# Two-layer hybrid: delta-rule recurrence, forget-gated attention, and SwiGLU over 256 tokens

A Trainium2 kernel in Tile, and a series of changes to it. Each change is traced through the code, then its result is given.

The kernel runs 256 tokens of width 2048 through a chunked recurrent layer, a gated attention layer, SwiGLU blocks and a final norm. `Stream` loads weights by DMA on the sync queue, and the large products run on the tensor engine over pairs of high and low `F32R` halves. Smaller work is written as Python generators such as `prepare`, `solve`, `merge`, `chain` and `forget`. `tick` advances them in turn while the kernel is traced, and the set `done` helps to fix the order in which their instructions are written. The tile framework derives waits on the chip from the recorded reads and writes of each pool tile. Background results go through `take`, which draws `bg` tiles from the four-slot PSUM pool `psb`.

## The inputs

The reference program's inputs, by name, type and shape:

~~~text
x: float32 [1, 256, 2048]
a_norm_g: float32 [1, 2048]
a_mix: float32 [1, 6, 2048]
a_w_rkv: float32 [1, 3, 2048, 2048]
a_w0: float32 [1, 2048]
a_w1: float32 [1, 2048, 96]
a_w2: float32 [1, 96, 2048]
a_a0: float32 [1, 2048]
a_a1: float32 [1, 2048, 96]
a_a2: float32 [1, 96, 2048]
a_g1: float32 [1, 2048, 256]
a_g2: float32 [1, 256, 2048]
a_k_k: float32 [1, 2048]
a_k_a: float32 [1, 2048]
a_r_k: float32 [1, 32, 64]
a_lnx_g: float32 [1, 2048]
a_lnx_b: float32 [1, 2048]
a_w_o: float32 [1, 2048, 2048]
b_norm_g: float32 [1, 2048]
b_w_in: float32 [1, 2048, 8288]
b_b_f: float32 [1, 32]
b_qn_g: float32 [1, 64]
b_kn_g: float32 [1, 64]
b_on_g: float32 [1, 2048]
b_w_o: float32 [1, 2048, 2048]
f_norm_g: float32 [2, 2048]
f_w_gu: float32 [2, 2048, 11264]
f_w_d: float32 [2, 5632, 2048]
final_g: float32 [2048]
~~~

## The kernel

This version passes the check below. Parts that the changes do not touch are left out, as marked.

~~~python
from collections import deque
from contextlib import ExitStack
import concourse.bass as bass
import concourse.tile as tile
from concourse import mybir
from concourse._compat import with_exitstack
F32 = mybir.dt.float32
F32R = mybir.dt.float32r
BF16 = mybir.dt.bfloat16
AF = mybir.ActivationFunctionType
ALU = mybir.AluOpType
AX = mybir.AxisListType
PSUM = bass.MemoryType.PSUM
DRAM = bass.MemoryType.DRAM
P = 128
T = 256
D = 2048
KT = D // P
H = 32
N = 64
C = 64
FF = 5632
NG = FF // 512
LORA = 96
GLORA = 256
NEG_HALF_EXP = -0.5 * 0.6065306597126334
A_GATE = 3
MASKED = -1.0e30
POW = 6
C_ID, C_TRI, C_IND, C_M, C_E, C_B8, C_LANE, C_I8, C_CAUSAL, C_END = 0, 128, 256, 258, 386, 450, 482, 486, 550, 678
A_OUT = [(0, 1, 0), (0, 2, 1), (0, 2, 2), (1, 1, 0), (0, 2, 3)] + [(2, 1, n) for n in range(4)] + [(3, 1, n) for n in range(4)]
# ... lines 32 to 51 left out
class Stream:
    NS = 3
    NW = 7
    def __init__(self, tc, ctx, plan, limit):
# ... lines 56 to 58 left out
        self.stage = ctx.enter_context(tc.tile_pool(name="stage", bufs=self.NS))
        self.wp = ctx.enter_context(tc.tile_pool(name="wp", bufs=self.NW))
        self.psm = ctx.enter_context(tc.tile_pool(name="psm", bufs=4, space=PSUM))
        self.psb = ctx.enter_context(tc.tile_pool(name="psb", bufs=4, space=PSUM))
# ... lines 63 to 76 left out
    def deepen(self, pool):
        self.extra, self.turn = pool, -1
    def add(self, gen):
        self.pend.append(gen)
    def tick(self):
        while self.pend and len(self.act) < self.limit:
            self.act.append(self.pend.popleft())
        for gen in list(self.act):
            if next(gen, "end") == "end":
                self.act.remove(gen)
    def until(self, cond):
        n = 0
        while not cond():
            self.tick()
            n += 1
            assert n < 5000, "no progress"
    def take(self):
        while self.avail == 0:
            yield
        self.avail -= 1
        return self.psb.tile([P, 512], F32, name="bg")
    def give(self, n=1):
        self.avail += n
    def _load(self, upto):
        while self.loaded <= min(upto, len(self.pieces) - 1):
            load, k0, cnt, n, rows = self.pieces[self.loaded]
            st = self.stage.tile([P, 1024], F32, name="st")
            load(self.nc.sync, st[:, : cnt * n].rearrange("p (k n) -> p k n", n=n), k0, cnt)
            self.raw[self.loaded] = st
            self.loaded += 1
    def _ensure(self, p):
        nc = self.nc
        last = min(p + self.NW - 1 + 2 * (self.extra is not None), len(self.blocks) - 1)
        while self.halved <= last:
# ... lines 111 to 117 left out
            hi = pool.tile([P, 512], F32R, name="wh")
            lo = pool.tile([P, 512], F32R, name="wl")
# ... lines 120 to 127 left out
    def gemm(self, name, lhs, ready=None):
# ... lines 129 to 132 left out
        ps = [self.psm.tile([P, 512], F32, name="mm") for _ in range(2)]
# ... lines 134 to 149 left out
def columns(w, r0, c0, n):
    def load(eng, dst, k0, cnt):
        r = r0 + k0 * P
        src = w[r : r + cnt * P, c0 : c0 + n].rearrange("(k p) n -> p k n", p=P)
        eng.dma_start(dst, src)
    return load
def lora_rows(w2, bias, c0):
    def load(eng, dst, k0, cnt):
        eng.dma_start(dst[:LORA, 0, :], w2[:, c0 : c0 + 512])
        eng.dma_start(dst[LORA : LORA + 1, 0, :], bias[None, c0 : c0 + 512])
    return load
@with_exitstack
def hybrid_kernel(ctx, tc, const, x, a_norm_g, a_mix, a_w_rkv, a_w0, a_w1, a_w2, a_a0, a_a1, a_a2,
# ... lines 163 to 168 left out
    def gate_plan(g):
        return (f"g2{g}", columns(a_g2[0], 0, g * 512, 512), GLORA, 512)
# ... lines 171 to 180 left out
    def ff_plan(l):
        p = []
        for n in range(NG):
            p.append((f"gate{l}{n}", columns(f_w_gu[l], 0, n * 512, 512), D, 512))
            p.append((f"up{l}{n}", columns(f_w_gu[l], 0, FF + n * 512, 512), D, 512))
        return p + [(f"down{l}{n}", columns(f_w_d[l], 0, n * 512, 512), FF, 512) for n in range(4)]
# ... lines 187 to 193 left out
    S = Stream(tc, ctx, plan, 4)
    mm = nc.tensor.matmul
    big = ctx.enter_context(tc.tile_pool(name="big", bufs=1))
    small = ctx.enter_context(tc.tile_pool(name="small", bufs=1))
    junk = ctx.enter_context(tc.tile_pool(name="junk", bufs=1))
    dram = ctx.enter_context(tc.tile_pool(name="dram", bufs=1, space=DRAM))
    def xcols():
        return [big.tile([P, 2, 512], F32, name=f"x{g}") for g in range(4)]
    def pair(tag):
        return [big.tile([P, KT, T], F32R, name=f"{tag}{i}") for i in range(2)]
    X = xcols()
# ... lines 205 to 207 left out
    cst = small.tile([P, C_END], F32, name="cst")
    nc.scalar.dma_start(cst[:, :], const)
    ident = cst[:, C_ID : C_ID + P]
    pw = small.tile([P, 8], F32, name="pw")
    nc.vector.memset(pw[:, :], -0.5)
    one = small.tile([P, 1], F32, name="one")
    nc.vector.memset(one[:, :], 1.0)
    gcol = small.tile([P, 176], F32, name="gcol")
    ss = small.tile([P, 2, 4], F32, name="ss")
    rst = small.tile([P, 2], F32, name="rst")
    rsh = small.tile([P, 2], F32, name="rsh")
    done = set()
    def now(gen):
        try:
            while True:
                next(gen)
        except StopIteration as e:
            return e.value
    def stats(g, both=False):
        for t in range(2):
            jk = junk.tile([P, 512], BF16, name=f"jk{t}")
            if both and t:
                nc.vector.scalar_tensor_tensor(
                    jk[:, :], X[g][:, t, :], 1.0, X[g][:, t, :], op0=ALU.mult, op1=ALU.mult, accum_out=ss[:, t, g : g + 1]
                )
                continue
            nc.scalar.activation(jk[:, :], X[g][:, t, :], AF.Square, accum_out=ss[:, t, g : g + 1])
    def finish_stats():
        nc.vector.tensor_reduce(rst[:, :], ss[:, :, :], AX.X, ALU.add)
        nc.vector.tensor_scalar(rst[:, :], rst[:, :], 1.0 / D, 1e-6, op0=ALU.mult, op1=ALU.add)
        nc.gpsimd.tensor_tensor(rst[:, :], rst[:, :], pw[:, 0:2], op=ALU.pow)
    def split_scaled(dst, kt, cols, src, scale):
        nc.scalar.activation(dst[0][:, kt, cols], src, AF.Copy, scale=scale)
        nc.vector.scalar_tensor_tensor(
            dst[1][:, kt, cols], src, scale, dst[0][:, kt, cols].bitcast(F32),
            op0=ALU.mult, op1=ALU.subtract,
        )
    def spread(src, dst, g, goff, key):
        for j in range(2):
            tp = yield from S.take()
# ... lines 248 to 260 left out
    def add_residual(ps, g):
        for t in range(2):
            nc.vector.tensor_tensor(X[g][:, t, :], ps[t][:, :], X[g][:, t, :], op=ALU.add)
    def has(key, kt):
        return (key, kt) in done
    def lhs_of(halves):
        return lambda kt: (halves[0][:, kt, :], halves[1][:, kt, :])
    G_MIX, G_A, G_F, G_B, G_ON = 0, 96, 112, 144, 160
    with ExitStack() as actx:
        a1 = actx.enter_context(tc.tile_pool(name="a1", bufs=1))
        rv = actx.enter_context(tc.tile_pool(name="rv", bufs=2))
        vdram = dram.tile([T, D], F32, name="vdram")
        loraw = {}
        with ExitStack() as bctx:
            st = bctx.enter_context(tc.tile_pool(name="st1", bufs=1))
            rot = bctx.enter_context(tc.tile_pool(name="rot", bufs=4))
            lw = bctx.enter_context(tc.tile_pool(name="lw", bufs=2))
            gr = st.tile([P, 2, P], F32, name="gr")
# ... lines 279 to 291 left out
            hT = st.tile([P, KT, T + 1], F32, name="hT")
            xx = st.tile([P, KT, T], F32, name="xx")
            nc.vector.memset(hT[:, :, 0:1], 0.0)
            xk, xv = pair("xa"), pair("xb")
            def xm(i, kt, hi, lo):
                f = rot.tile([P, T], F32, name="xmf")
                c = G_MIX + 16 * i + kt
                nc.vector.scalar_tensor_tensor(
                    f[:, :], xx[:, kt, :], gcol[:, c : c + 1], hT[:, kt, 1 : T + 1], op0=ALU.mult, op1=ALU.add
                )
                nc.scalar.copy(hi, f[:, :])
                nc.vector.tensor_tensor(lo, f[:, :], hi.bitcast(F32), op=ALU.subtract)
            def begin():
                dg = st.tile([P, 2, P], F32, name="dg")
# ... lines 306 to 323 left out
            def mixed(i, dst, key):
                for kt in range(KT):
                    xm(i, kt, dst[0][:, kt, :], dst[1][:, kt, :])
                    done.add((key, kt))
                    yield
            def lora(name, w1, m, i, evac):
# ... lines 330 to 333 left out
                for kt in range(KT):
                    if kt % per == 0:
                        r = lw.tile([P, per, m], F32, name="lr")
                        nc.sync.dma_start(r[:, :, :], w1[kt * P : (kt + per) * P, :].rearrange("(k p) n -> p k n", p=P))
                        lh = lw.tile([P, per, m], F32R, name="lh")
                        ll = lw.tile([P, per, m], F32R, name="ll")
# ... lines 340 to 344 left out
                    hi = rot.tile([P, T], F32R, name="xlh")
                    lo = rot.tile([P, T], F32R, name="xll")
# ... lines 347 to 358 left out
            def halves(name, rows, src, func=None):
                hi = a1.tile([P, T], F32R, name=name + "h")
                lo = a1.tile([P, T], F32R, name=name + "l")
                f = rot.tile([P, T], F32, name="xmf")
                nc.scalar.activation(f[0:rows, :], src, func or AF.Copy)
                nc.scalar.copy(hi[0:rows, :], f[0:rows, :])
                nc.vector.tensor_tensor(lo[0:rows, :], f[0:rows, :], hi[0:rows, :].bitcast(F32), op=ALU.subtract)
                nc.scalar.copy(hi[rows : rows + 1, :], one[rows : rows + 1, 0:1].broadcast_to([1, T]))
                nc.vector.tensor_scalar(lo[rows : rows + 1, :], one[rows : rows + 1, 0:1].broadcast_to([1, T]), 0.0, None, op0=ALU.mult)
                loraw[name] = (hi, lo)
            def gate_halves(ps):
                hi = a1.tile([P, 2, T], F32R, name="gh")
                lo = a1.tile([P, 2, T], F32R, name="gl")
                for b in range(2):
                    f = rot.tile([P, T], F32, name="xmf")
                    nc.scalar.activation(f[:, :], ps[:, b * T : (b + 1) * T], AF.Tanh, scale=0.5)
                    nc.vector.tensor_scalar(f[:, :], f[:, :], 0.5, 0.5, op0=ALU.mult, op1=ALU.add)
                    nc.scalar.copy(hi[:, b, :], f[:, :])
                    nc.vector.tensor_tensor(lo[:, b, :], f[:, :], hi[:, b, :].bitcast(F32), op=ALU.subtract)
                loraw["g"] = (hi, lo)
            def early():
                yield from mixed(2, xv, "xv")
                yield from lora("w", a_w1[0], LORA, 3, lambda ps: halves("w", LORA, ps[0:LORA, 0:T], AF.Tanh))
                yield from lora("a", a_a1[0], LORA, 4, lambda ps: halves("a", LORA, ps[0:LORA, 0:T]))
                yield from lora("g", a_g1[0], GLORA, 5, gate_halves)
                done.add(("lora", 0))
# ... lines 385 to 388 left out
            K = None
            ps = S.gemm("k0", lhs_of(xk), ready=lambda kt: has("xk", kt))
            S.until(lambda: not S.act and not S.pend)
            K = xcols()
            def keep_k(ps, g):
                for t in range(2):
                    nc.scalar.copy(K[g][:, t, :], ps[t][:, :])
            keep_k(ps, 0)
            S.add(early())
# ... lines 398 to 401 left out
            for g in range(4):
                ps = S.gemm(f"v{g}", lhs_of(xv), ready=lambda kt: has("xv", kt))
                for t in range(2):
                    vt = rv.tile([P, 512], F32, name="rv")
                    nc.scalar.copy(vt[:, :], ps[t][:, :])
                    nc.sync.dma_start(vdram[t * P : (t + 1) * P, g * 512 : (g + 1) * 512], vt[:, :])
            S.until(lambda: not S.act and not S.pend)
        with ExitStack() as bctx:
            g1 = bctx.enter_context(tc.tile_pool(name="sg", bufs=1))
            u1 = bctx.enter_context(tc.tile_pool(name="u1", bufs=1))
            u2 = bctx.enter_context(tc.tile_pool(name="u2", bufs=2))
            u3 = bctx.enter_context(tc.tile_pool(name="u3", bufs=3))
            u4 = bctx.enter_context(tc.tile_pool(name="u4", bufs=4))
            ring = [big.tile([P, 4, 8, P], F32, name=f"xb{i}") for i in range(2)]
# ... lines 416 to 420 left out
            def bc(v, g, name):
                t_ = g1.tile([P, 512], F32, name=name)
                nc.sync.dma_start(t_[:, :], v[g * 512 : (g + 1) * 512].partition_broadcast(P))
                return t_
            h4 = lambda ap: ap.rearrange("p (h n) -> p h n", n=N)
            flat = lambda a: a[:, :, :].rearrange("p h n -> p (h n)")
            order = [(g, t) for g in range(4) for t in range(2)]
            half = [slice(0, C), slice(C, P)]
            hsl = [slice(h * N, h * N + N) for h in range(8)]
            def wait(*keys):
                while not all(k in done for k in keys):
                    yield
            def prepare():
                for i, (g, t) in enumerate(order):
                    yield from wait(("r", g))
                    tw, ta = wat[g][0][t], wat[g][1][t]
                    vk, va, vr = vec[g][:3]
                    k = K[g][:, t, :]
                    r = rts[g][t]
                    ps = yield from S.take()
                    pc = yield from S.take()
                    mm(ps[:, :], cst[:, C_TRI : C_TRI + P], tw[:, :], start=True, stop=True)
                    for h in range(8):
                        mm(pc[0:C, 2 * h : 2 * h + 2], tw[:, hsl[h]], cst[:, C_IND : C_IND + 2], start=True, stop=True)
                    kk = u1.tile([P, 512], F32, name="kk")
                    nc.vector.tensor_tensor(kk[:, :], k, vk[:, :], op=ALU.mult)
                    sq = u1.tile([P, 512], F32, name="rr")
                    nc.scalar.activation(sq[:, :], kk[:, :], AF.Square)
                    yield
                    yield
                    yield
                    WW = u1.tile([P, 2, 512], F32, name="WW")
                    W, Wp = WW[:, 0, :], WW[:, 1, :]
                    Wi = u1.tile([P, 512], F32, name="Wi")
                    wc = u3.tile([P, 8], F32, name="wc")
                    nc.vector.tensor_tensor(Wp, ps[:, :], tw[:, :], op=ALU.subtract)
                    nc.scalar.activation(W, ps[:, :], AF.Exp)
                    nc.scalar.activation(Wi[:, :], ps[:, :], AF.Exp, scale=-1.0)
                    for c in range(2):
                        nc.scalar.activation(wc[half[c], :], pc[0:C, c : 16 + c : 2], AF.Exp)
                    S.give(2)
                    n8 = u1.tile([P, 8], F32, name="n8")
                    nc.vector.tensor_reduce(n8[:, :], h4(sq[:, :]), AX.X, ALU.add)
                    nc.vector.tensor_scalar(n8[:, :], n8[:, :], 1e-24, None, op0=ALU.max)
                    nc.gpsimd.tensor_tensor(n8[:, :], n8[:, :], pw[:, :], op=ALU.pow)
                    yield
                    yield
                    yield
                    nc.scalar.activation(Wp, Wp, AF.Exp)
                    k2 = u1.tile([P, 512], F32, name="k2")
                    nc.vector.scalar_tensor_tensor(k2[:, :], ta[:, :], -1.0, va[:, :], op0=ALU.add, op1=ALU.mult)
# ... lines 472 to 475 left out
                    rr = u1.tile([P, 512], F32, name="rr")
                    bon = u3.tile([P, 8], F32, name="bon")
# ... lines 478 to 492 left out
                    if i >= 2:
                        yield from wait(("chain", i - 2))
                    kb, far, M = kbs[i % 2], fars[i % 2], Ms[i % 2]
                    units[i] = dict(kb=kb, far=far, wc=wc, bon=bon, M=M)
                    for c in range(2):
                        nc.vector.scalar_tensor_tensor(
                            kb[half[1 - c], c, :], kk[half[c], :], 0.5, Wi[half[c], :], op0=ALU.mult, op1=ALU.mult
                        )
                    for j in range(2):
                        tp = yield from S.take()
                        for p in range(4):
                            nc.tensor.transpose(tp[:, p * P : (p + 1) * P], WW[:, j, p * P : (p + 1) * P], ident)
                        if j == 0:
                            for c in range(2):
                                nc.vector.tensor_tensor(kb[half[c], c, :], k2[half[c], :], Wi[half[c], :], op=ALU.mult)
                        tpv = tp[:, :].rearrange("f (p c t) -> f p c t", p=4, c=2)
                        for c in range(2):
                            for q in range(2):
                                dst = far[half[1 - c]].rearrange("f (p j) n -> f p j n", j=2)[:, :, q, j * C : (j + 1) * C]
                                nc.scalar.copy(dst, tpv[half[q], :, c, :])
                        S.give()
                    fkb = u1.tile([P, 8, P], F32, name="WW")
                    for c in range(2):
                        tk = yield from S.take()
                        for p in range(4):
                            nc.tensor.transpose(tk[:, p * P : (p + 1) * P], kb[:, c, p * P : (p + 1) * P], ident)
                        yield
                        tkv = tk[:, :].rearrange("f (p t) -> f p t", p=4)
                        for q in range(2):
                            dst = fkb[half[1 - c]].rearrange("f (p j) n -> f p j n", j=2)[:, :, q, :]
                            nc.scalar.copy(dst, tkv[half[q], :, :])
                        S.give()
                    yield
                    for c in range(2):
                        us = half[1 - c]
                        for b in range(2):
                            pm = yield from S.take()
                            for h in range(4):
                                mm(pm[:, h * P : (h + 1) * P], fkb[us, b * 4 + h, :], far[us, b * 4 + h, :], start=True, stop=True)
                            yield
                            nc.vector.tensor_tensor(
                                M[:, c * 8 + b * 4 : c * 8 + b * 4 + 4, :], pm[:, :].rearrange("p (h n) -> p h n", n=P),
                                cst[:, C_M : C_M + P].unsqueeze(1).broadcast_to([P, 4, P]), op=ALU.mult,
                            )
                            S.give()
                    done.add(("prep", i))
            where = [(2, 0), (3, 0), (0, 1), (1, 1)]
            quad = [slice(32 * q, 32 * q + 32) for q in range(4)]
            def solve():
                for i in range(8):
# ... lines 543 to 546 left out
                    M = u["M"]
                    Dg, Ti, Tt = [u2.tile([P, 8, 32], F32, name=n) for n in ("Dg", "Ti", "Tt")]
                    u["blocks"] = Dg, Ti, Tt
                    for q, c in where:
                        o = C + 32 * (q % 2)
                        nc.scalar.copy(Dg[quad[q], :, :], M[quad[q], c * 8 : c * 8 + 8, o : o + 32])
                    yield
                    Xs = u1.tile([P, 8, 32], F32, name="Xb")
                    E = u1.tile([P, 4, 8, 8], F32, name="E")
                    A8, T8, pr = E[:, 0], E[:, 1], E[:, 2]
                    nc.vector.tensor_tensor(
                        Xs[:, :, :], Dg[:, :, :], cst[:, C_B8 : C_B8 + 32].unsqueeze(1).broadcast_to([P, 8, 32]), op=ALU.mult
                    )
                    nc.vector.transpose(Ti[:, :, :], Xs[:, :, :].rearrange("p h (b t) -> p t h b", t=8))
                    nc.vector.tensor_reduce(A8, Ti[:, :, :].rearrange("p t (g s) -> p t s g", s=8), AX.X, ALU.add)
                    nc.gpsimd.tensor_copy(T8, cst[:, C_I8 : C_I8 + 64].rearrange("p (a b) -> p a b", b=8))
                    yield
                    for r in range(1, 8):
# ... lines 565 to 570 left out
                    nc.vector.tensor_tensor(
                        Xs[:, :, :].rearrange("p j (b t) -> p j b t", t=8),
                        T8.rearrange("p t j -> p j t").unsqueeze(2).broadcast_to([P, 8, 4, 8]),
                        cst[:, C_LANE : C_LANE + 4].unsqueeze(1).unsqueeze(3).broadcast_to([P, 8, 4, 8]), op=ALU.mult,
                    )
                    nc.vector.transpose(Ti[:, :, :].rearrange("p h (b j) -> p j h b", j=8), Xs[:, :, :])
                    nc.vector.transpose(flat(Tt), flat(Ti))
                    done.add(("solved", i))
            def merge():
                TTs = [u1.tile([P, 8, N], F32, name=f"TT{i}") for i in range(2)]
                for t_ in TTs:
                    nc.gpsimd.memset(t_[:, :, 0:32], 0.0)
                for i in range(8):
# ... lines 584 to 588 left out
                    Xs = u1.tile([P, 8, 32], F32, name="Xs")
                    for e in range(2):
                        E = u1.tile([P, 8, 32], F32, name="El")
# ... lines 592 to 623 left out
                    TT = u["TT"] = TTs[i % 2]
# ... lines 625 to 629 left out
                    for h in range(8):
                        for c in range(2):
                            q = 2 * (1 - c)
                            mm(px[quad[q], 256 + h * 32 : 288 + h * 32], Xs[quad[q + 1], h, :], Tt[quad[q + 1], h, :], start=True, stop=True, tile_position=(32 * q + 32, 32 * q))
                    for c in range(2):
                        us = half[1 - c]
                        nc.scalar.copy(M[us, c * 8 : c * 8 + 8, C : 2 * C], far[us, :, C : 2 * C])
                    for q in (0, 2):
                        nc.scalar.copy(TT[quad[q], :, 32:N], px[quad[q], 256:512].rearrange("p (h n) -> p h n", n=32))
                    S.give()
                    done.add(("inv", i))
            def values(g, t, c):
                a, b = u2.tile([P, 512], F32, name="sv"), u4.tile([P, 512], F32, name="vu")
                r0 = t * P + c * C
                for d in (a, b):
                    nc.sync.dma_start(d[half[c], :], vdram[r0 : r0 + C, g * 512 : g * 512 + 512])
                return a, b
            def chain():
                nxt = values(0, 0, 0)
                for i, (g, t) in enumerate(order):
                    u = units.get(i)
                    if t == 0:
                        nc.gpsimd.memset(nxt[0][half[1], :], 0.0)
                    yield from wait(("inv", i))
                    u = units[i]
                    M, far, kb, TT, wc, bon = [u[n] for n in ("M", "far", "kb", "TT", "wc", "bon")]
                    if i >= 2:
                        yield from wait(("post", i - 2))
                        yield
                    Y = u2.tile([P, 512], F32, name="Y")
                    vus = []
                    for c in range(2):
                        first = t == 0 and c == 0
                        last = t == 1 and c == 1
                        vs, us = half[c], half[1 - c]
                        sv, vu = nxt
                        vus.append(vu)
                        if c == 0:
                            nxt = values(g, t, 1)
                        elif i < 7:
                            if i:
                                yield from wait(("gated", i - 1))
                            nxt = values(*order[i + 1], 0)
                        pb = yield from S.take()
                        for h, hs in enumerate(hsl):
                            mm(pb[us, hs], M[:, c * 8 + h, C : 2 * C], sv[:, hs], start=True, stop=True)
                            if not first:
                                mm(pb[vs, hs], far[us, h, 0:C], sv[us, hs], start=h == 0, stop=False)
                        yield
                        yield
                        nc.scalar.copy(vu[us, :], pb[us, :])
                        pu = yield from S.take()
                        for h, hs in enumerate(hsl):
                            mm(pu[us, hs], TT[us, h, :], vu[us, hs], start=True, stop=True)
                        yield
                        nc.scalar.copy(vu[us, :], pu[us, :])
                        for h, hs in enumerate(hsl):
                            if not last:
                                mm(pu[vs, hs], kb[:, c, hs], vu[:, hs], start=True, stop=True)
                        for h, hs in enumerate(hsl):
                            mm(pb[vs, hs], M[:, c * 8 + h, 0:C], vu[:, hs], start=first, stop=first or h == 7)
                        if not last:
                            new = nxt[0][vs, :]
                            w = wc[vs, :].unsqueeze(2).broadcast_to([C, 8, N])
                            if first:
                                nc.vector.tensor_tensor(h4(new), h4(pu[vs, :]), w, op=ALU.mult)
                            else:
                                nc.vector.tensor_tensor(new, pu[vs, :], sv[us, :], op=ALU.add)
                                nc.vector.tensor_tensor(h4(new), h4(new), w, op=ALU.mult)
                        nc.scalar.copy(Y[vs, :], pb[vs, :])
                        S.give(2)
                        yield
# ... lines 702 to 704 left out
            def post(i, g, t, Y, vus, bon):
# ... lines 706 to 708 left out
                m8 = u1.tile([P, 8], F32, name="m8")
# ... lines 710 to 715 left out
                y2 = u1.tile([P, 512], F32, name="Bs")
                r8 = u1.tile([P, 8], F32, name="r8")
                for h, hs in enumerate(hsl):
                    nc.scalar.activation(y2[:, hs], Y[:, hs], AF.Square, bias=m8[:, h : h + 1], accum_out=r8[:, h : h + 1])
                yield
                nc.vector.tensor_scalar(r8[:, :], r8[:, :], 1.0 / N, 64e-5, op0=ALU.mult, op1=ALU.add)
# ... lines 722 to 748 left out
                if t == 0:
                    yield from wait(("elem", g, 1))
                    yF[g] = big.tile([P, 4, T], F32, name=f"x{g}")
# ... lines 752 to 754 left out
            def halve(yT):
                for kt in range(KT):
                    g, j = divmod(kt, 4)
                    yield from wait(("post", 2 * g + 1))
                    src = yF[g][:, j, :]
                    nc.scalar.copy(yT[0][:, kt, :], src)
                    nc.vector.tensor_tensor(yT[1][:, kt, :], src, yT[0][:, kt, :].bitcast(F32), op=ALU.subtract)
                    done.add(("y", kt))
                    yield
# ... lines 764 to 768 left out
            def gate(g):
                if g:
                    S.until(lambda: ("gated", 2 * g - 1) in done)
                vec[g] += [bc(v, g, nm) for v, nm in ((a_lnx_g[0], "vg"), (a_lnx_b[0], "vb"))]
                ps = S.gemm(f"g2{g}", lambda kt: (loraw["g"][0][:, kt, :], loraw["g"][1][:, kt, :]))
                gts[g] = []
                for t in range(2):
                    a = g1.tile([P, 512], F32, name=f"gt{t}")
                    nc.scalar.copy(a[:, :], ps[t][:, :])
                    gts[g].append(a)
                done.add(("g2", g))
            for g in range(4):
# ... lines 781 to 784 left out
                for t in range(2):
                    a = rv.tile([P, 512], F32, name="rv")
# ... lines 787 to 792 left out
                for t in range(2):
                    a = g1.tile([P, 512], F32, name=f"tw{t}")
# ... lines 795 to 799 left out
                for t in range(2):
                    a = g1.tile([P, 512], F32, name=f"ta{t}")
# ... lines 802 to 810 left out
            for i, (g, m, n) in enumerate(A_OUT):
# ... lines 812 to 815 left out
                if X[n] is None:
# ... lines 817 to 819 left out
                    X[n] = big.tile([P, 2, 512], F32, name=f"x{slot}")
# ... lines 821 to 830 left out
    def swiglu(l, fx, finish):
        with ExitStack() as fctx:
            fp = fctx.enter_context(tc.tile_pool(name=f"ff{l}", bufs=3))
            hp = fctx.enter_context(tc.tile_pool(name=f"fh{l}", bufs=1))
            ha = pair("xa")
            hb = [hp.tile([P, 28, T], F32R, name=f"hb{i}") for i in range(2)]
            def at(i, k):
                return (ha[i], k) if k < KT else (hb[i], k - KT)
            def turn(n, t, h):
                tp = yield from S.take()
                for j in range(4):
                    nc.tensor.transpose(tp[:, j * P : (j + 1) * P], h[:, j * P : (j + 1) * P], ident)
                yield
                src = tp[:, :].rearrange("p (k n) -> p k n", n=P)
                hi, lo = [b[:, k : k + 4, t * P : (t + 1) * P] for b, k in (at(0, 4 * n), at(1, 4 * n))]
                nc.scalar.copy(hi, src)
                nc.vector.tensor_tensor(lo, src, hi.bitcast(F32), op=ALU.subtract)
                S.give()
                done.add((f"h{l}", n, t))
                yield
            def lhs(k):
                (a, i), (b, j) = at(0, k), at(1, k)
                return a[:, i, :], b[:, j, :]
            for n in range(NG):
                ps = S.gemm(f"gate{l}{n}", lhs_of(fx), ready=lambda kt: has(f"f{l}", kt))
                sg = []
                for t in range(2):
                    a = fp.tile([P, 512], F32, name="silu")
                    nc.scalar.activation(a[:, :], ps[t][:, :], AF.Silu, scale=rst[:, t : t + 1])
                    sg.append(a)
                ps = S.gemm(f"up{l}{n}", lhs_of(fx))
                for t in range(2):
                    h = fp.tile([P, 512], F32, name="hid")
# ... lines 864 to 866 left out
                    S.add(turn(n, t, h))
            nxt = pair("xb") if l == 0 else None
            for n in range(4):
                ps = S.gemm(f"down{l}{n}", lhs, ready=lambda kt: (f"h{l}", kt // 4, 1) in done)
# ... lines 871 to 876 left out
    with ExitStack() as bctx:
        b1 = bctx.enter_context(tc.tile_pool(name="b1", bufs=1))
        b2 = bctx.enter_context(tc.tile_pool(name="b2", bufs=2))
        S.deepen(bctx.enter_context(tc.tile_pool(name="wx", bufs=2)))
        cdram = dram.tile([H, T], F32, name="cdram")
        oT = pair("xa")
        alpha = b1.tile([P, 2, 2 * H], F32, name="alpha")
        cq = b1.tile([P, 2, H], F32, name="cq")
        bf = b1.tile([H, 1], F32, name="bf")
        nc.gpsimd.dma_start(bf[:, :], b_b_f[0][:, None])
        gains = b1.tile([P, 2], F32, name="gains")
        for j in range(2):
            nc.gpsimd.dma_start(gains[j * N : j * N + N, 0:1], b_qn_g[0][:, None])
            nc.gpsimd.dma_start(gains[j * N : j * N + N, 1:2], b_kn_g[0][:, None])
        nc.vector.tensor_scalar(gains[:, 0:1], gains[:, 0:1], N ** -0.5, None, op0=ALU.mult)
        nc.vector.tensor_scalar(rsh[:, :], rst[:, :], 0.5, None, op0=ALU.mult)
        def forget():
            ps = yield from S.take()
            for kt in range(KT):
                if kt % 2 == 0:
                    r = b1.tile([P, 2, 96], F32, name="fr")
                    nc.sync.dma_start(r[:, :, :], b_w_in[0][kt * P : (kt + 2) * P, 4 * D : 4 * D + 96].rearrange("(k p) n -> p k n", p=P))
                    lh = b1.tile([P, 2, 96], F32R, name="fh")
                    ll = b1.tile([P, 2, 96], F32R, name="fl")
                    for _ in range(4 if kt else 8):
                        yield
                    nc.scalar.copy(lh[:, :, :], r[:, :, :])
                    nc.vector.tensor_tensor(ll[:, :, :], r[:, :, :], lh[:, :, :].bitcast(F32), op=ALU.subtract)
                    yield
                    yield
                    yield
                    yield
                o = ps[0:96, 0:T]
                xh, xl = bx[0][:, kt, :], bx[1][:, kt, :]
                while not has("b", kt):
                    yield
                    yield
                mm(o, lh[:, kt % 2, :], xh, start=kt == 0, stop=False)
                mm(o, ll[:, kt % 2, :], xh, start=False, stop=False)
                mm(o, lh[:, kt % 2, :], xl, start=False, stop=kt == KT - 1)
                yield
            dg = b1.tile([P, T], F32, name="ta")
            for t in range(2):
                nc.vector.tensor_scalar(dg[:, t * P : (t + 1) * P], ident, rst[:, t : t + 1], None, op0=ALU.mult)
            pr = yield from S.take()
            ones = b1.tile([P, P], F32, name="tb")
            nc.vector.memset(ones[:, :], 1.0)
            mm(pr[:, 0:T], ones[:, :], dg[:, :], start=True, stop=True)
            yield
            yield
            rb = b1.tile([P, T], F32, name="tb")
            nc.scalar.copy(rb[:, :], pr[:, 0:T])
            S.give()
            yield
            yield
            z = b1.tile([96, T], F32, name="z")
# ... lines 933 to 940 left out
            e = b1.tile([H, T], F32, name="ta")
            nc.scalar.activation(e[:, :], zz, AF.Abs)
            nc.scalar.activation(e[:, :], e[:, :], AF.Exp, scale=-1.0)
            nc.scalar.activation(e[:, :], e[:, :], AF.Ln, bias=1.0)
            nc.vector.scalar_tensor_tensor(zz, zz, 0.0, e[:, :], op0=ALU.min, op1=ALU.subtract)
            cc = b1.tile([H, T], F32, name="tb")
            nc.vector.tensor_tensor_scan(cc[:, :], one[0:H, 0:1].broadcast_to([H, T]), zz, 0.0, op0=ALU.mult, op1=ALU.add)
            nc.scalar.mul(e[:, :], cc[:, :], -1.0)
            nc.sync.dma_start(cdram[:, :], e[:, :])
            yield
            for j in range(2):
                q = slice(H + j * H, 2 * H + j * H)
                nc.scalar.activation(z[q, :], z[q, :], AF.Tanh, scale=0.5)
                nc.vector.tensor_scalar(z[q, :], z[q, :], 0.5, 0.5, op0=ALU.mult, op1=ALU.add)
            yield
# ... lines 956 to 958 left out
            yield
            tp = yield from S.take()
            for t in range(2):
                nc.tensor.transpose(tp[:, t * P : t * P + 96], z[:, t * P : (t + 1) * P], ident[0:96, 0:96])
# ... lines 963 to 970 left out
        def b8(a):
            return a.unsqueeze(2).broadcast_to([P, 8, N])
        def keep(ps, name, pool):
            o = pool.tile([P, 2, 512], F32, name=name)
            for t in range(2):
                nc.scalar.activation(o[:, t, :], ps[t][:, :], AF.Copy, scale=rst[:, t : t + 1])
            return o
        def shifted(cur, g, j):
            prev = b1.tile([P, 2, 512], F32, name="prev")
            nc.vector.memset(prev[0:1, 0, :], 0.0)
            nc.sync.dma_start(prev[1:P, :, :], cur[0 : P - 1, :, :])
            nc.sync.dma_start(prev[0:1, 1, :], cur[P - 1 : P, 0, :])
            for _ in range(5):
                yield
            while "forget" not in done:
                yield
            for t in range(2):
                a = alpha[:, t, j * H + g * 8 : j * H + g * 8 + 8]
                nc.vector.tensor_tensor(prev[:, t, :], prev[:, t, :], cur[:, t, :], op=ALU.subtract)
                nc.vector.tensor_tensor(h8(prev[:, t, :]), h8(prev[:, t, :]), b8(a), op=ALU.mult)
                nc.vector.tensor_tensor(cur[:, t, :], cur[:, t, :], prev[:, t, :], op=ALU.add)
        def scale_rms(cur, scale, eps, then=None):
            ns = []
            for t in range(2):
                jk = b1.tile([P, 512], F32, name="sq")
                nc.scalar.activation(jk[:, :], cur[:, t, :], AF.Square)
                yield
                yield
                yield
                n8 = b2.tile([P, 8], F32, name=f"n8{t}")
                nc.vector.tensor_reduce(n8[:, :], h8(jk[:, :]), AX.X, ALU.add)
                nc.vector.tensor_scalar(n8[:, :], n8[:, :], scale, eps, op0=ALU.mult, op1=ALU.add)
                nc.gpsimd.tensor_tensor(n8[:, :], n8[:, :], pw[:, :], op=ALU.pow)
                ns.append(n8)
            for t in range(2):
                for _ in range(POW):
                    yield
                nc.vector.tensor_tensor(h8(cur[:, t, :]), h8(cur[:, t, :]), b8(ns[t][:, :]), op=ALU.mult)
                if then:
                    then(t)
            yield
            yield
        def head_norm(cur, dst, col):
            yield from scale_rms(cur, 1.0 / N, 1e-6)
            for j in range(2):
                tp = yield from S.take()
                for i in range(2):
                    for t in range(2):
                        c = (2 * j + i) * P
                        nc.tensor.transpose(tp[:, i * T + t * P : i * T + (t + 1) * P], cur[:, t, c : c + P], ident)
                yield
                nc.scalar.activation(
# ... lines 1023 to 1027 left out
        def head(g, h, qT, kT, cb, v, o):
# ... lines 1029 to 1035 left out
            sc = b2.tile([P, 3 * P], F32, name="sc")
            nm = b2.tile([P, 4], F32, name="nm")
# ... lines 1038 to 1054 left out
            pT = b2.tile([P, 3 * P], F32, name="pT")
# ... lines 1056 to 1069 left out
        def attend(g, q, k, held):
            qT = b2.tile([P, 4, T], F32, name="qT")
            kT = b2.tile([P, 4, T], F32, name="kT")
# ... lines 1073 to 1081 left out
            cb = b1.tile([P, 8, 3 * P], F32, name="cb")
# ... lines 1083 to 1097 left out
            o = b1.tile([P, 2, 512], F32, name="o")
# ... lines 1099 to 1113 left out
            def gated(t):
                nc.vector.scalar_tensor_tensor(o[:, t, :], held["g"][:, t, :], 1.0, o[:, t, :], op0=ALU.add, op1=ALU.mult)
# ... lines 1116 to 1119 left out
        for g in range(4):
# ... lines 1121 to 1133 left out
            a = b1.tile([P, 2, 512], F32, name="gt")
# ... lines 1135 to 1150 left out
    fin = ctx.enter_context(tc.tile_pool(name="fin", bufs=2))
    def finish(n, _):
        a = fin.tile([P, 512], F32, name="fg")
        nc.sync.dma_start(a[:, :], final_g[n * 512 : (n + 1) * 512].partition_broadcast(P))
        for t in range(2):
            nc.vector.tensor_tensor(X[n][:, t, :], X[n][:, t, :], a[:, :], op=ALU.mult)
# ... lines 1157 to 1164 left out
_INS = ["x", "a_norm_g", "a_mix", "a_w_rkv", "a_w0", "a_w1", "a_w2", "a_a0", "a_a1", "a_a2", "a_g1", "a_g2",
        "a_k_k", "a_k_a", "a_r_k", "a_lnx_g", "a_lnx_b", "a_w_o", "b_norm_g", "b_w_in", "b_b_f", "b_qn_g",
        "b_kn_g", "b_on_g", "b_w_o", "f_norm_g", "f_w_gu", "f_w_d", "final_g"]
_OUTS = [((1, T, D), "float32")]
def kernel(**inputs):
# ... lines 1170 to 1176 left out
    for name in ["const"] + _INS:
        a = constants() if name == "const" else _np.ascontiguousarray(inputs[name])
        arrays[f"in_{name}_dram"] = a
        args.append(nc.dram_tensor(f"in_{name}_dram", a.shape, _mybir.dt.from_np(a.dtype), kind="ExternalInput").ap())
    for i, (shape, dtype) in enumerate(_OUTS):
        dt = _mybir.dt.from_np(_np.dtype(dtype))
        args.append(nc.dram_tensor(f"out_{i}_dram", shape, dt, kind="ExternalOutput").ap())
# ... lines 1184 to 1189 left out
~~~

## The check

Each version is built for the chip and then run in the instruction-level simulator with its race detector on. The run must end, and the outputs must be finite and agree with the reference within bounds. A version can fail by a data race (a PSUM bank conflict among them), a semaphore race, a deadlock, NaN or inf, wrong values, a read of memory that it has not written, or a refusal by the build. The simulator fills memory that was never written with NaN and refuses most reads of bytes that still belong to an earlier tile. Tile gives a tile its slot at its first write; tiles of one tag take their slots in the order in which the code first writes them, while other ready work may be reordered; a deadlock over slots is found when the kernel is built.

## Change 1, to the kernel above

~~~diff
--- before.py
+++ after.py
@@ -978,7 +978,9 @@
         def shifted(cur, g, j):
             prev = b1.tile([P, 2, 512], F32, name="prev")
             nc.vector.memset(prev[0:1, 0, :], 0.0)
-            nc.sync.dma_start(prev[1:P, :, :], cur[0 : P - 1, :, :])
+            nc.sync.dma_start(prev[1:113, :, :], cur[0:112, :, :])
+            nc.sync.dma_start(prev[113:127, :, :], cur[112:126, :, :])
+            nc.sync.dma_start(prev[127:P, :, :], cur[126:127, :, :])
             nc.sync.dma_start(prev[0:1, 1, :], cur[P - 1 : P, 0, :])
             for _ in range(5):
                 yield
~~~

This change splits the DMA in `shifted` that copies rows of `cur` one partition down into `prev` into three DMAs over consecutive partition ranges. Two things are to be checked: whether the three destination ranges cover `prev[1:P]` exactly, each with its source in `cur` one row above, and whether the subtract that reads `prev` waits for every DMA that fills it.

The three destinations are `prev[1:113, :, :]`, `prev[113:127, :, :]` and `prev[127:P, :, :]`. They hold 112, 14 and 1 partitions, 127 in all, and each begins where the one before ends. The sources `cur[0:112, :, :]`, `cur[112:126, :, :]` and `cur[126:127, :, :]` have the same counts and start one partition lower. So `prev[1:P]` is covered once, each row from the row above. Row 0 still comes from the memset for t = 0 and from `cur[P - 1 : P, 0, :]` for t = 1.

The subtract reads `prev[:, t, :]` on all 128 partitions. The Trainium skill's page "DMA: Bandwidth & Descriptors" says that transfers on one queue may land out of order and that only the full semaphore count means landed. `prev` is a pool tile, so each of the three writers is recorded, and the subtract waits for each one's completion. Their ranges are disjoint, so they need no order among themselves. The add that overwrites `cur` waits likewise for the DMAs that read it.

Verdict: it passes the check.

Result: the version passed the check.

## Change 2, to the kernel above

~~~diff
--- before.py
+++ after.py
@@ -946,7 +946,7 @@
             cc = b1.tile([H, T], F32, name="tb")
             nc.vector.tensor_tensor_scan(cc[:, :], one[0:H, 0:1].broadcast_to([H, T]), zz, 0.0, op0=ALU.mult, op1=ALU.add)
             nc.scalar.mul(e[:, :], cc[:, :], -1.0)
-            nc.sync.dma_start(cdram[:, :], e[:, :])
+            nc.scalar.dma_start(cdram[:, :], e[:, :])
             yield
             for j in range(2):
                 q = slice(H + j * H, 2 * H + j * H)
~~~

This change issues the store of `e` into `cdram` from the scalar engine's DMA queue instead of the sync engine's. Two things are to be checked: whether the store still reads `e` only after `nc.scalar.mul` has completed its write, and whether every later load of `cdram` waits for the store's completion though it is now issued from another queue.

`nc.scalar.mul(e[:, :], cc[:, :], -1.0)` writes the `F32` tile `e`, 32 partitions of 256 values, and the store reads the same bytes. Both now stand on the scalar engine, but the order does not rest on that. `e` is a pool tile of tag `ta`, so the write and the read are recorded, and the DMA is issued after a wait for the completion of the `mul`. The slot of `e` is released only once the store has completed. The copy has `F32` on both sides, so no cast ties it to another queue.

`cdram` is a tile of the pool `dram`, and its accesses are recorded in the same way. The store keeps its line ahead of the same `yield`, so its place among the traced accesses is unchanged. The Trainium skill's page "DMA: Bandwidth & Descriptors" says that completion is not in order even on one queue. Loads therefore depended on the store's semaphore before, and they wait for the same full count now.

Verdict: it passes the check.

Result: the version passed the check.

## Change 3, on top of change 1

~~~diff
--- before.py
+++ after.py
@@ -457,7 +457,8 @@
                     nc.scalar.activation(W, ps[:, :], AF.Exp)
                     nc.scalar.activation(Wi[:, :], ps[:, :], AF.Exp, scale=-1.0)
                     for c in range(2):
-                        nc.scalar.activation(wc[half[c], :], pc[0:C, c : 16 + c : 2], AF.Exp)
+                        for q in range(2):
+                            nc.scalar.activation(wc[half[c], q:8:2], pc[half[q], c:8:2], AF.Exp)
                     S.give(2)
                     n8 = u1.tile([P, 8], F32, name="n8")
                     nc.vector.tensor_reduce(n8[:, :], h4(sq[:, :]), AX.X, ALU.add)
@@ -523,15 +524,18 @@
                             nc.scalar.copy(dst, tkv[half[q], :, :])
                         S.give()
                     yield
-                    for c in range(2):
-                        us = half[1 - c]
-                        for b in range(2):
-                            pm = yield from S.take()
-                            for h in range(4):
-                                mm(pm[:, h * P : (h + 1) * P], fkb[us, b * 4 + h, :], far[us, b * 4 + h, :], start=True, stop=True)
-                            yield
+                    for b in range(2):
+                        pm = []
+                        for c in range(2):
+                            pm.append((yield from S.take()))
+                        for h in range(4):
+                            for c in range(2):
+                                us = half[1 - c]
+                                mm(pm[c][:, h * P : (h + 1) * P], fkb[us, b * 4 + h, :], far[us, b * 4 + h, :], start=True, stop=True)
+                        yield
+                        for c in range(2):
                             nc.vector.tensor_tensor(
-                                M[:, c * 8 + b * 4 : c * 8 + b * 4 + 4, :], pm[:, :].rearrange("p (h n) -> p h n", n=P),
+                                M[:, c * 8 + b * 4 : c * 8 + b * 4 + 4, :], pm[c][:, :].rearrange("p (h n) -> p h n", n=P),
                                 cst[:, C_M : C_M + P].unsqueeze(1).broadcast_to([P, 4, P]), op=ALU.mult,
                             )
                             S.give()
@@ -673,7 +677,8 @@
                         pb = yield from S.take()
                         for h, hs in enumerate(hsl):
                             mm(pb[us, hs], M[:, c * 8 + h, C : 2 * C], sv[:, hs], start=True, stop=True)
-                            if not first:
+                        if not first:
+                            for h, hs in enumerate(hsl):
                                 mm(pb[vs, hs], far[us, h, 0:C], sv[us, hs], start=h == 0, stop=False)
                         yield
                         yield
@@ -891,29 +896,33 @@
         nc.vector.tensor_scalar(gains[:, 0:1], gains[:, 0:1], N ** -0.5, None, op0=ALU.mult)
         nc.vector.tensor_scalar(rsh[:, :], rst[:, :], 0.5, None, op0=ALU.mult)
         def forget():
+            r = b1.tile([P, KT, 96], F32, name="cb")
+            for j in range(2):
+                src = b_w_in[0][j * D // 2 : (j + 1) * D // 2, 4 * D : 4 * D + 96]
+                nc.scalar.dma_start(r[:, 8 * j : 8 * j + 8, :], src.rearrange("(k p) n -> p k n", p=P))
             ps = yield from S.take()
+            for _ in range(12):
+                yield
+            lh, ll = [], []
+            for j in range(2):
+                a, b = b2.tile([P, 8, 96], F32R, name="qT"), b2.tile([P, 8, 96], F32R, name="kT")
+                rj = r[:, 8 * j : 8 * j + 8, :]
+                nc.scalar.copy(a[:, :, :], rj)
+                nc.vector.tensor_tensor(b[:, :, :], rj, a[:, :, :].bitcast(F32), op=ALU.subtract)
+                lh.append(a)
+                ll.append(b)
+                yield
+                yield
             for kt in range(KT):
-                if kt % 2 == 0:
-                    r = b1.tile([P, 2, 96], F32, name="fr")
-                    nc.sync.dma_start(r[:, :, :], b_w_in[0][kt * P : (kt + 2) * P, 4 * D : 4 * D + 96].rearrange("(k p) n -> p k n", p=P))
-                    lh = b1.tile([P, 2, 96], F32R, name="fh")
-                    ll = b1.tile([P, 2, 96], F32R, name="fl")
-                    for _ in range(4 if kt else 8):
-                        yield
-                    nc.scalar.copy(lh[:, :, :], r[:, :, :])
-                    nc.vector.tensor_tensor(ll[:, :, :], r[:, :, :], lh[:, :, :].bitcast(F32), op=ALU.subtract)
-                    yield
-                    yield
-                    yield
-                    yield
                 o = ps[0:96, 0:T]
                 xh, xl = bx[0][:, kt, :], bx[1][:, kt, :]
                 while not has("b", kt):
                     yield
                     yield
-                mm(o, lh[:, kt % 2, :], xh, start=kt == 0, stop=False)
-                mm(o, ll[:, kt % 2, :], xh, start=False, stop=False)
-                mm(o, lh[:, kt % 2, :], xl, start=False, stop=kt == KT - 1)
+                wh, wl = lh[kt // 8][:, kt % 8, :], ll[kt // 8][:, kt % 8, :]
+                mm(o, wh, xh, start=kt == 0, stop=False)
+                mm(o, wl, xh, start=False, stop=False)
+                mm(o, wh, xl, start=False, stop=kt == KT - 1)
                 yield
             dg = b1.tile([P, T], F32, name="ta")
             for t in range(2):
@@ -946,7 +955,7 @@
             cc = b1.tile([H, T], F32, name="tb")
             nc.vector.tensor_tensor_scan(cc[:, :], one[0:H, 0:1].broadcast_to([H, T]), zz, 0.0, op0=ALU.mult, op1=ALU.add)
             nc.scalar.mul(e[:, :], cc[:, :], -1.0)
-            nc.sync.dma_start(cdram[:, :], e[:, :])
+            nc.scalar.dma_start(cdram[:, :], e[:, :])
             yield
             for j in range(2):
                 q = slice(H + j * H, 2 * H + j * H)
~~~

This change rewrites how `wc` reads `pc`, interleaves the `pm` and separates the `pb` matmuls, and makes `forget` load its weights at once into tiles tagged `cb`, `qT` and `kT`, with scalar-queue DMAs. Two things are to be checked: whether `prepare`'s matmuls write every element of `pc` that the `Exp` reads, for the right head, and whether `forget`'s borrowed slots are released before `attend` needs them.

The matmuls `mm(pc[0:C, 2 * h : 2 * h + 2], tw[:, hsl[h]]` are unchanged. Over eight heads they fill partitions 0 to 63, columns 0 to 15, with head h and chunk c in column 2h + c. The new `Exp` reads `pc[half[q], c:8:2]`. For c = 0, q = 0 that is partitions 0 to 63, columns 0, 2, 4, 6, all written. For q = 1 it is partitions 64 to 127, where no line writes `pc`.

`take` gives `pc` one of four `bg` slots, and `begin` alone draws eight such tiles before `prepare` starts, so those bytes belong to earlier holders of the slot. The read at q = 1 is refused. A second fault stands beside it: at q = 0 the columns hold heads 0 to 3, while `wc[half[c], q:8:2]` takes heads 0, 2, 4, 6. Those are only wrong values, compared at the end, so the refused read is met first.

`forget` frees its borrowed slots after its own copies and matmuls, which need nothing from `attend`. It closes no circle.

Verdict: it reads memory that it has not written, or goes out of bounds.

Result: the version read memory that it had not written, or went out of bounds.

~~~text
RuntimeError: Attempt to read data for psum tensor bg_2792 (id: 38) accessed memory that's potentially conflicting with
  - bg_283 (line 97, id: 8)
  - bg_672 (line 97, id: 14)
~~~

## Change 4, to the kernel above

~~~diff
--- before.py
+++ after.py
@@ -440,8 +440,8 @@
                     ps = yield from S.take()
                     pc = yield from S.take()
                     mm(ps[:, :], cst[:, C_TRI : C_TRI + P], tw[:, :], start=True, stop=True)
-                    for h in range(8):
-                        mm(pc[0:C, 2 * h : 2 * h + 2], tw[:, hsl[h]], cst[:, C_IND : C_IND + 2], start=True, stop=True)
+                    for p in range(4):
+                        mm(pc[:, 2 * p : 2 * p + 2], tw[:, p * P : (p + 1) * P], cst[:, C_IND : C_IND + 2], start=True, stop=True)
                     kk = u1.tile([P, 512], F32, name="kk")
                     nc.vector.tensor_tensor(kk[:, :], k, vk[:, :], op=ALU.mult)
                     sq = u1.tile([P, 512], F32, name="rr")
~~~

This change replaces the eight per-head matmuls into `pc[0:C]` with four matmuls, each covering two heads and writing two columns on all partitions of `pc`. Two things are to be checked: whether every column that the `Exp` reads through `pc[0:C, c : 16 + c : 2]` has been written, and whether each value it reads belongs to the head whose column of `wc` it fills.

The loop `for p in range(4)` writes `pc[:, 2 * p : 2 * p + 2]`, so the written columns are 0 to 7, on all 128 partitions. The reader is unchanged: `nc.scalar.activation(wc[half[c], :], pc[0:C, c : 16 + c : 2], AF.Exp)`. For c = 0 it reads columns 0, 2, 4, 6, 8, 10, 12 and 14 on partitions 0 to 63. Columns 8 to 14 have no writer in this tile. `take` hands out `bg` tiles from four slots, and `begin` alone draws eight before `prepare` starts, so those bytes belong to the slot's earlier holder. Such a read is refused.

The stationary operand `tw[:, p * P : (p + 1) * P]` spans two heads of 64 columns. On partitions 0 to 63, column 2p + c therefore holds head 2p, and head 2p + 1 lies on partitions 64 to 127, which the `Exp` never reads. Column 1 of `wc` would take head 2, column 2 head 4. This second fault yields only wrong values, which are compared at the end, so the refused read comes before it.

Verdict: it reads memory that it has not written, or goes out of bounds.

Result: the version read memory that it had not written, or went out of bounds.

~~~text
RuntimeError: Attempt to read data for psum tensor bg_2792 (id: 38) accessed memory that's potentially conflicting with
  - bg_672 (line 97, id: 14)
~~~
